# A change to a kernel

A Trainium2 kernel in Tile. Each change is traced through the code before it is run; then its result is given, and at the end why.

## The inputs

From the reference program:

~~~python
D_MODEL = 1024
BATCH = 1
SEQ = 1024
DEPTH = 2
N_MIXERS = 2
N_CONV_LAYERS = (DEPTH + 1) // 2
N_ATTN_LAYERS = DEPTH // 2
WIDTH = D_MODEL
N_PROJ = 4
CONV_K = 3
N_DIFF_HEADS = 8
HEAD_DIM = 64
V_DIM = 2 * HEAD_DIM
N_MAPS = 2 * N_DIFF_HEADS
NUM_BUCKETS = 32
MAX_EXACT = NUM_BUCKETS // 2
REL_MAX_DIST = 128
Q_BLOCK = 128
RMS_EPS = 1e-6
kernel_name = "hybrid_shortconv_diffattn_trunk"
_drawn_inputs = setup_inputs
def setup_inputs(seed: int = 0) -> dict:
    key = jax.random.key(seed)
    ks = jax.random.split(key, 13)
    f32 = jnp.float32
    x = jax.random.normal(ks[0], (BATCH, SEQ, D_MODEL), f32)
    norm_g = 1.0 + 0.02 * jax.random.normal(ks[1], (DEPTH, D_MODEL), f32)
    w_in = jax.random.normal(ks[2], (DEPTH, D_MODEL, N_PROJ * WIDTH), f32) * D_MODEL ** -0.5
    w_out = jax.random.normal(ks[3], (DEPTH, WIDTH, D_MODEL), f32) * WIDTH ** -0.5
    conv_w = jax.random.normal(ks[4], (N_CONV_LAYERS, WIDTH, CONV_K), f32) * CONV_K ** -0.5
    lambda_q1 = 0.1 * jax.random.normal(ks[5], (N_ATTN_LAYERS, HEAD_DIM), f32)
    lambda_k1 = 0.1 * jax.random.normal(ks[6], (N_ATTN_LAYERS, HEAD_DIM), f32)
    lambda_q2 = 0.1 * jax.random.normal(ks[7], (N_ATTN_LAYERS, HEAD_DIM), f32)
    lambda_k2 = 0.1 * jax.random.normal(ks[8], (N_ATTN_LAYERS, HEAD_DIM), f32)
    subln_g = 1.0 + 0.02 * jax.random.normal(ks[9], (N_ATTN_LAYERS, V_DIM), f32)
    rel_bias = 0.5 * jax.random.normal(ks[10], (NUM_BUCKETS, N_MAPS), f32)
    final_g = 1.0 + 0.02 * jax.random.normal(ks[11], (D_MODEL,), f32)
    return {"x": x, "norm_g": norm_g, "w_in": w_in, "w_out": w_out, "conv_w": conv_w,
            "lambda_q1": lambda_q1, "lambda_k1": lambda_k1, "lambda_q2": lambda_q2,
            "lambda_k2": lambda_k2, "subln_g": subln_g, "rel_bias": rel_bias,
            "final_g": final_g}
def setup_inputs(seed=0):
    import zlib
    import numpy as np
    out = dict(_drawn_inputs(seed))
    spreads = {}
    factors = {'lambda_q1': 64.0,
     'lambda_q2': 3.051,
     'lambda_k2': 4.731,
     'subln_g': 21.768,
     'final_g': 8.003}
    for name, (base, spread) in spreads.items():
        noise = np.random.default_rng([zlib.crc32(name.encode()), seed]).standard_normal(out[name].shape)
        drawn = base * np.exp(spread * noise) if base else spread * noise
        out[name] = __import__('jax').numpy.asarray(drawn.astype(out[name].dtype))
    for name, factor in factors.items():
        out[name] = (out[name] * factor).astype(out[name].dtype)
    return out
~~~

## The kernel

This version passes the check below.

~~~python
import math
from contextlib import ExitStack
import numpy as np
import concourse.bass as bass
import concourse.tile as tile
from concourse import mybir
from concourse._compat import with_exitstack
from concourse.masks import make_identity
F32 = mybir.dt.float32
F32R = mybir.dt.float32r
F16 = mybir.dt.float16
AF = mybir.ActivationFunctionType
ALU = mybir.AluOpType
AX = mybir.AxisListType.X
PSUM = bass.MemoryType.PSUM
DRAM = bass.MemoryType.DRAM
P = 128
D = 1024
S = 1024
KC = D // P
NH = 8
HD = 64
NMAPS = 16
NBUCK = 32
EPS = 1e-6
LAM_INIT = 0.8 - 0.6 * math.exp(-0.3)
MASK = -3.0e38
STRIP = 384
class Ring:
    def __init__(self, pool, tags):
        self.pool, self.tags, self.n = pool, tags, 0
    def tile(self, shape, dtype, name):
        tag = self.tags[self.n % len(self.tags)]
        self.n += 1
        return self.pool.tile(shape, dtype, tag=tag, name=name)
@with_exitstack
def trunk(ctx: ExitStack, tc: tile.TileContext, a: dict, out: bass.AP):
    nc = tc.nc
    V, A, G, T = nc.vector, nc.scalar, nc.gpsimd, nc.tensor
    dma = nc.sync.dma_start
    def f(t):
        return t.bitcast(F32)
    const = ctx.enter_context(tc.tile_pool(name="const", bufs=1))
    xp = ctx.enter_context(tc.tile_pool(name="xp", bufs=KC))
    wp = ctx.enter_context(tc.tile_pool(name="wp", bufs=1))
    sl = ctx.enter_context(tc.tile_pool(name="sl", bufs=1))
    sm = ctx.enter_context(tc.tile_pool(name="sm", bufs=1))
    dram = ctx.enter_context(tc.tile_pool(name="dram", bufs=1, space=DRAM))
    psm = ctx.enter_context(tc.tile_pool(name="psm", bufs=2, space=PSUM))
    pss = ctx.enter_context(tc.tile_pool(name="pss", bufs=2, space=PSUM))
    psa = ctx.enter_context(tc.tile_pool(name="psa", bufs=2, space=PSUM))
    WARM = 10
    def ring(name, n):
        return Ring(sl, [f"{name}{i}" for i in range(n)])
    r_k, r_q, r_v, r_v1, r_z = ring("k", 4), ring("q", 5), ring("v", 4), ring("u", 2), ring("z", 2)
    r_p1, r_p2, r_at = ring("pa", 2), ring("pb", 2), ring("at", 4)
    y_tags = r_k.tags + r_q.tags + r_v.tags + r_v1.tags + r_at.tags[:1]
    free = r_z.tags + r_p1.tags + r_p2.tags + r_at.tags[1:]
    g_sb = const.tile([P, 2, KC], F32, name="g_sb")
    dma(out=g_sb, in_=a["norm_g"])
    ident = const.tile([P, P], F32, name="ident")
    ident16 = const.tile([P, P], F16, name="ident16")
    ones_r = const.tile([P, P], F32R, name="ones_r")
    ones = f(ones_r)
    neghalf = const.tile([P, KC], F32, name="neghalf")
    cw = const.tile([P, KC, 3], F32, name="cw")
    fg = const.tile([P, KC], F32, name="fg")
    gsub = const.tile([P, 1], F32, name="gsub")
    rcol = const.tile([P, KC], F32, name="rcol")
    r_bc = const.tile([P, S], F32, name="r_bc")
    def constants():
        make_identity(nc, ident)
        V.tensor_copy(out=ident16, in_=ident)
        V.memset(neghalf, 1.0)
        V.tensor_copy(out=ones_r, in_=neghalf[:, 0:1].to_broadcast([P, P]))
        V.memset(neghalf, -0.5)
        dma(out=cw, in_=a["conv_w"])
        V.tensor_scalar(out=cw, in0=cw, scalar1=0.5, scalar2=None, op0=ALU.mult)
        dma(out=fg, in_=a["final_g"])
        dma(out=gsub, in_=a["subln_g"])
        V.tensor_scalar(out=gsub, in0=gsub, scalar1=0.5 * (1.0 - LAM_INIT), scalar2=None, op0=ALU.mult)
    zero = sl.tile([P, 512], F16, tag=free[0], name="zero")
    V.memset(zero, 0.0)
    warm = psa.tile([P, 512], F32, tag="av", name="warm")
    for i in range(WARM):
        T.matmul(warm, lhsT=zero[:, :P], rhs=zero, start=True, stop=True)
    def unit(src, dst=None, raw=None, lo=None):
        wr = wp.tile([P, D], F32, tag="wr", bufs=1, name="wr") if raw is None else raw
        dma(out=wr, in_=src)
        wh, wl = dst or [wp.tile([P, D], F32R, tag=t, bufs=2, name=t) for t in ("wh", "wl")]
        with tc.high_priority():
            A.activation(out=wh, in_=wr, func=AF.Copy)
            (lo or G).tensor_tensor(out=wl, in0=wr, in1=f(wh), op=ALU.subtract)
        return wh, wl
    def mm3(ps, wh, wl, rh, rl, ranges, ks=range(KC)):
        for k in ks:
            s = slice(k * P, (k + 1) * P)
            for w, r in ((wh, rh), (wh, rl), (wl, rh)):
                for o, t, n in ranges:
                    T.matmul(ps[:, o:o + n], lhsT=w[:, s], rhs=r[k][:, t:t + n],
                             start=(k == 0 and r is rh and w is wh), stop=(k == KC - 1 and w is wl))
    HALF = (slice(0, 512), slice(512, 1024))
    FULL = ((0, 0, 512), (512, 512, 512))
    def new_x():
        xh = [xp.tile([P, S], F32R, tag="xh", name=f"xh{k}") for k in range(KC)]
        xl = [xp.tile([P, S], F32R, tag="xl", name=f"xl{k}") for k in range(KC)]
        return xh, xl
    def norm_cols(sqs, n, rdst):
        cps = psa.tile([P, 512], F32, tag="av", name="cps")
        for b in range(n):
            for i, sq in enumerate(sqs):
                T.matmul(cps[:, b:b + 1], lhsT=sq[:, b * P:(b + 1) * P], rhs=ones[:, 0:1],
                         start=(i == 0), stop=(i == len(sqs) - 1))
        ms = const.tile([P, KC], F32, tag="ms", bufs=1, name="ms")
        V.tensor_scalar(out=ms[:, :n], in0=cps[:, :n], scalar1=1.0 / D, scalar2=EPS, op0=ALU.mult, op1=ALU.add)
        G.tensor_tensor(out=rdst, in0=ms[:, :n], in1=neghalf[:, :n], op=ALU.pow)
    def norm_rows(rsrc, dst, n, tag):
        for b0 in range(0, n, 4):
            nb = min(4, n - b0)
            dg = sl.tile([P, nb, P], F32, tag=tag, name="dg")
            V.tensor_tensor(out=dg, in0=ident.unsqueeze(1).to_broadcast([P, nb, P]),
                            in1=rsrc[:, b0:b0 + nb].unsqueeze(2).to_broadcast([P, nb, P]), op=ALU.mult)
            bps = psa.tile([P, 512], F32, tag="av", name="bps")
            T.matmul(bps[:, :nb * P], lhsT=ones, rhs=dg.rearrange("p a b -> p (a b)"), start=True, stop=True)
            A.activation(out=dst[:, b0 * P:(b0 + nb) * P], in_=bps[:, :nb * P], func=AF.Copy)
        return bps
    x2d = dram.tile([KC, P, S], F32, name="x2d")
    yd = dram.tile([NH, 2, P, 512], F32, name="yd")
    stripd = dram.tile([NMAPS, STRIP], F32, name="stripd")
    t_r2, t_acc, t_sq, t_v, t_xr, t_t = free[0], free[1], free[2], free[3], free[4:6], free[6:8]
    r_xr, r_t = Ring(sl, t_xr), Ring(sl, t_t)
    xh, xl = new_x()
    w3 = [(sl.tile([P, D], F32R, tag=y_tags[7 + 3 * u], name="w3h"),
           sl.tile([P, D], F32R, tag=y_tags[8 + 3 * u], name="w3l"),
           sl.tile([P, D], F32, tag=y_tags[9 + 3 * u], name="w3r")) for u in range(3)]
    ps3 = [[(pss.tile([P, 1024], F32, tag="sc", name="big"), FULL)],
           [(pss.tile([P, 1024], F32, tag="sc", name="big"), FULL)],
           [(psm.tile([P, 512], F32, tag="mm", name="mm"), ((0, 0, 512),)),
            (psm.tile([P, 512], F32, tag="mm", name="mm"), ((0, 512, 512),))]]
    acc = sl.tile([P, S], F32, tag=t_acc, name="acc")
    xrs = {}
    def pieces(k):
        return HALF if k == 0 else (slice(0, S),)
    def load_x(k):
        xrs[k] = r_xr.tile([P, S], F32, name="xr")
        for s in pieces(k):
            dma(out=xrs[k][:, s], in_=a["xT"][k][:, s])
    def split_x(k):
        xr = xrs.pop(k)
        for s in pieces(k):
            V.tensor_scalar(out=xh[k][:, s], in0=xr[:, s], scalar1=g_sb[:, 0, k:k + 1], scalar2=None, op0=ALU.mult)
            V.scalar_tensor_tensor(out=xl[k][:, s], in0=xr[:, s], scalar=g_sb[:, 0, k:k + 1], in1=f(xh[k])[:, s],
                                   op0=ALU.mult, op1=ALU.subtract)
        if k == 0:
            A.activation(out=acc, in_=xr, func=AF.Square)
            return
        sq = sl.tile([P, S], F32, tag=t_sq, name="sq")
        A.activation(out=sq, in_=xr, func=AF.Square)
        G.tensor_tensor(out=acc, in0=acc, in1=sq, op=ALU.add)
    for k2 in range(0, KC, 2):
        s2 = slice(k2 * P, (k2 + 2) * P)
        for u, (wh, wl, wr) in enumerate(w3):
            dma(out=wr[:, s2], in_=a["w_in0"][u][:, s2])
            if u == 0:
                load_x(k2)
        load_x(k2 + 1)
        for u, (wh, wl, wr) in enumerate(w3):
            A.activation(out=wh[:, s2], in_=wr[:, s2], func=AF.Copy)
            G.tensor_tensor(out=wl[:, s2], in0=wr[:, s2], in1=f(wh)[:, s2], op=ALU.subtract)
        for k in (k2, k2 + 1):
            split_x(k)
            for (wh, wl, _), pts in zip(w3, ps3):
                for pt, rng in pts:
                    mm3(pt, wh, wl, xh, xl, rng, ks=(k,))
        if k2 == 0:
            constants()
    norm_cols([acc], KC, rcol)
    norm_rows(rcol, r_bc, KC, t_acc)
    r2 = sl.tile([P, S], F32, tag=t_r2, name="r2")
    V.tensor_tensor(out=r2, in0=r_bc, in1=r_bc, op=ALU.mult)
    yh = [sl.tile([P, S], F32R, tag=y_tags[2 * k], name=f"yh{k}") for k in range(KC)]
    yl = [sl.tile([P, S], F32R, tag=y_tags[2 * k + 1], name=f"yl{k}") for k in range(KC)]
    for c in range(KC):
        ps = {}
        for gi, gname in enumerate("cuzb"):
            if c == 0 and gi < 3:
                ps[gname] = [pt[:, o:o + 512] for pt, rng in ps3[gi] for o, _, _ in rng]
            else:
                wh, wl = unit(a["w_in0"][4 * c + gi])
                pt = pss.tile([P, 1024], F32, tag="sc", name="big")
                mm3(pt, wh, wl, xh, xl, FULL)
                ps[gname] = [pt[:, s] for s in HALF]
            if gname == "c":
                crs = []
                for i, s in enumerate(HALF):
                    cr = sm.tile([P, 512], F32, tag="hi", bufs=2, name="cr")
                    if c == 0:
                        A.activation(out=cr, in_=ps["c"][i], func=AF.Copy)
                    else:
                        V.tensor_tensor(out=cr, in0=ps["c"][i], in1=r2[:, s], op=ALU.mult)
                    crs.append(cr)
            elif gname == "u":
                v = sl.tile([P, S], F32, tag=t_v, name="v")
                for i, s in enumerate(HALF):
                    V.tensor_tensor(out=v[:, s], in0=ps["u"][i], in1=crs[i], op=ALU.mult)
                if c == 0:
                    V.tensor_tensor(out=v, in0=v, in1=r2, op=ALU.mult)
                t = r_t.tile([P, S], F32, name="t")
                G.tensor_scalar(out=t, in0=v, scalar1=cw[:, c, 2:3], scalar2=0.0, op0=ALU.mult, op1=ALU.add)
                for j in (1, 2):
                    V.scalar_tensor_tensor(out=t[:, j:], in0=v[:, :S - j], scalar=cw[:, c, 2 - j:3 - j],
                                           in1=t[:, j:], op0=ALU.mult, op1=ALU.add)
            elif gname == "z":
                zs = []
                for i, s in enumerate(HALF):
                    zr = sm.tile([P, 512], F32, tag="lo", bufs=2, name="zr")
                    V.tensor_tensor(out=zr, in0=ps["z"][i], in1=r_bc[:, s], op=ALU.mult)
                    th = sm.tile([P, 512], F32, tag=("dgh", "dgl")[i], name="th")
                    A.activation(out=th, in_=zr, func=AF.Tanh, scale=0.5)
                    V.scalar_tensor_tensor(out=th, in0=th, scalar=1.0, in1=zr, op0=ALU.add, op1=ALU.mult)
                    G.tensor_tensor(out=th, in0=th, in1=r_bc[:, s], op=ALU.mult)
                    zs.append(th)
                for i, s in enumerate(HALF):
                    G.tensor_tensor(out=t[:, s], in0=t[:, s], in1=zs[i], op=ALU.mult)
            else:
                for i, s in enumerate(HALF):
                    V.tensor_tensor(out=t[:, s], in0=ps["b"][i], in1=t[:, s], op=ALU.mult)
                A.activation(out=yh[c], in_=t, func=AF.Copy)
                V.tensor_tensor(out=yl[c], in0=t, in1=f(yh[c]), op=ALU.subtract)
    rb = sl.tile([NBUCK, NMAPS], F32, tag=t_r2, name="rb")
    dma(out=rb, in_=a["rel_bias"])
    oh = sl.tile([NBUCK, 256], F32, tag=t_sq, name="oh")
    dma(out=oh, in_=a["onehot"])
    bias_ps = psa.tile([P, 512], F32, tag="av", name="bias_ps")
    T.matmul(bias_ps[:NMAPS, :256], lhsT=rb, rhs=oh, start=True, stop=True)
    strip = sl.tile([NMAPS, STRIP], F32, tag=t_v, name="strip")
    V.memset(strip[:, :P - 1], MASK)
    V.tensor_copy(out=strip[:, P - 1:P + 255], in_=bias_ps[:NMAPS, :256])
    V.memset(strip[:, P + 255:], 0.0)
    dma(out=stripd, in_=strip)
    lq = sl.tile([P, 4, HD], F32, tag=t_r2, name="lq")
    dma(out=lq, in_=a["lam"].unsqueeze(0).partition_broadcast(P))
    lp = sl.tile([P, 2, HD], F32, tag=t_v, name="lp")
    V.tensor_tensor(out=lp, in0=lq[:, 0:4:2, :], in1=lq[:, 1:4:2, :], op=ALU.mult)
    ls = const.tile([P, 2], F32, name="ls")
    V.reduce_sum(out=ls, in_=lp, axis=AX)
    le = const.tile([P, 2], F32, name="le")
    A.activation(out=le, in_=ls, func=AF.Exp)
    lam = const.tile([P, 1], F32, name="lam")
    V.tensor_tensor(out=lam, in0=le[:, 0:1], in1=le[:, 1:2], op=ALU.subtract)
    V.tensor_scalar(out=lam, in0=lam, scalar1=LAM_INIT, scalar2=None, op0=ALU.add)
    lab = const.tile([P, 1], F32, name="lab")
    V.scalar_tensor_tensor(out=lab, in0=lam, scalar=-1.0, in1=lam, op0=ALU.mult, op1=ALU.max)
    V.tensor_scalar(out=lab, in0=lab, scalar1=1.0, scalar2=None, op0=ALU.add)
    V.reciprocal(out=lab, in_=lab)
    cc = const.tile([P, 1], F32, name="cc")
    V.tensor_scalar(out=cc, in0=lab, scalar1=2.0 ** 14, scalar2=None, op0=ALU.mult)
    nlam = const.tile([P, 1], F32, name="nlam")
    V.tensor_scalar(out=nlam, in0=lam, scalar1=-1.0, scalar2=None, op0=ALU.mult)
    ec2 = const.tile([P, 1], F32, name="ec2")
    V.tensor_scalar(out=ec2, in0=cc, scalar1=cc, scalar2=EPS, op0=ALU.mult, op1=ALU.mult)
    V.tensor_scalar(out=ec2, in0=ec2, scalar1=1e-37, scalar2=None, op0=ALU.max)
    xh, xl = new_x()
    acc = sl.tile([P, S], F32, tag=t_acc, name="acc")
    for d in range(KC):
        wh, wl = unit(a["w_out0"][d])
        xr = r_xr.tile([P, S], F32, name="xr")
        dma(out=xr, in_=a["xT"][d])
        pt = pss.tile([P, 1024], F32, tag="sc", name="big")
        mm3(pt, wh, wl, yh, yl, FULL)
        x2 = r_t.tile([P, S], F32, name="x2")
        V.tensor_tensor(out=x2, in0=pt, in1=xr, op=ALU.add)
        A.activation(out=xh[d], in_=x2, func=AF.Copy, scale=g_sb[:, 1, d:d + 1])
        V.scalar_tensor_tensor(out=xl[d], in0=x2, scalar=g_sb[:, 1, d:d + 1], in1=f(xh[d]),
                               op0=ALU.mult, op1=ALU.subtract)
        dma(out=x2d[d], in_=x2)
        if d == 0:
            A.activation(out=acc, in_=x2, func=AF.Square)
        else:
            sq = sl.tile([P, S], F32, tag=t_sq, name="sq")
            A.activation(out=sq, in_=x2, func=AF.Square)
            if d < KC - 1:
                G.tensor_tensor(out=acc, in0=acc, in1=sq, op=ALU.add)
    norm_cols([acc, sq], KC, rcol)
    norm_rows(rcol, r_bc, KC, t_acc)
    heads = [dict() for _ in range(NH)]
    def proj(src, halves=(0, 1)):
        wh, wl = unit(src)
        for half in halves:
            s = HALF[half]
            pt = psm.tile([P, 512], F32, tag="mm", name="mm")
            mm3(pt, wh, wl, xh, xl, ((0, s.start, 512),))
            yield half, s, pt
    def proj_z(h, keep=None):
        for half, s, pt in proj(a["w_in1"][2 * NH + h]):
            with tc.high_priority():
                zr = sm.tile([P, 512], F32, tag="tq", name="zr")
                V.tensor_tensor(out=zr, in0=pt, in1=r_bc[:, s], op=ALU.mult)
            th = sm.tile([P, 512], F32, tag="hi", bufs=2, name="th") if keep is None else keep[:, s]
            A.activation(out=th, in_=zr, func=AF.Tanh, scale=0.5)
            V.scalar_tensor_tensor(out=th, in0=th, scalar=1.0, in1=zr, op0=ALU.add, op1=ALU.mult)
            if keep is None:
                o = heads[h]["o"]
                G.tensor_tensor(out=o[:, s], in0=o[:, s], in1=th, op=ALU.mult)
                dma(out=yd[h, half], in_=o[:, s])
    def proj_qk(h, kind):
        if kind == "k":
            kt = heads[h]["k"] = [r_k.tile([P, S], F32R, name="kt") for m in range(2)]
        else:
            heads[h]["q"] = {}
        for half, s, pt in proj(a["w_in1"][(NH if kind == "k" else 0) + h], dict.fromkeys(g // 2 for g in order(h))):
            with tc.high_priority():
                tq = sm.tile([P, 512], F32, tag="tq", name="tq")
                if kind == "k":
                    V.scalar_tensor_tensor(out=tq, in0=pt, scalar=HD ** -0.5, in1=r_bc[:, s],
                                           op0=ALU.mult, op1=ALU.mult)
                else:
                    V.tensor_tensor(out=tq, in0=pt, in1=r_bc[:, s], op=ALU.mult)
                hi = sm.tile([P, 512], F32R, tag="hi", bufs=2, name="hi")
                lo = sm.tile([P, 512], F32R, tag="lo", bufs=2, name="lo")
                A.activation(out=hi, in_=tq, func=AF.Copy)
                G.tensor_tensor(out=lo, in0=tq, in1=f(hi), op=ALU.subtract)
            if kind == "k":
                for m in range(2):
                    ms = slice(m * HD, (m + 1) * HD)
                    dma(out=f(kt[m])[0:HD, s], in_=f(hi)[ms])
                    dma(out=f(kt[m])[HD:P, s], in_=f(lo)[ms])
                continue
            for g in (g for g in order(h) if g // 2 == half):
                qt = r_q.tile([P, 2, 2, 256], F32R, name="qt")
                heads[h]["q"][g] = qt
                ts = slice((g % 2) * 256, (g % 2 + 1) * 256)
                for m in range(2):
                    ms = slice(m * HD, (m + 1) * HD)
                    dma(out=f(qt)[0:HD, m, 0, :], in_=f(hi)[ms, ts])
                    dma(out=f(qt)[HD:P, m, 0, :], in_=f(lo)[ms, ts])
                    dma(out=f(qt)[0:HD, m, 1, :], in_=f(lo)[ms, ts])
                    dma(out=f(qt)[HD:P, m, 1, :], in_=f(hi)[ms, ts])
    def proj_v(j):
        vt = heads[2 * j]["v"] = heads[2 * j + 1]["v"] = []
        ws = [unit(a["w_v"][j, i]) for i in range(2)]
        for tp in range(KC // 2):
            if tp % 2 == 0:
                ring = r_v1 if tp else r_v
                vt.append([ring.tile([P, 4, 256], F32R, name="vt") for part in range(2)])
            vh, vl = (t[:, 2 * (tp % 2):2 * (tp % 2) + 2, :] for t in vt[tp // 2])
            pt = psm.tile([P, 2, 256], F32, tag="mm", name="mm")
            for i in range(2):
                ts = slice((2 * tp + i) * P, (2 * tp + i + 1) * P)
                for k in range(KC):
                    wh, wl = ws[k // 4]
                    kk = slice((k % 4) * 256, (k % 4 + 1) * 256)
                    T.matmul(pt[:, i, :], lhsT=xh[k][:, ts], rhs=wh[:, kk], start=(k == 0), stop=False)
                    T.matmul(pt[:, i, :], lhsT=xh[k][:, ts], rhs=wl[:, kk], start=False, stop=False)
                    T.matmul(pt[:, i, :], lhsT=xl[k][:, ts], rhs=wh[:, kk], start=False, stop=(k == KC - 1))
            with tc.high_priority():
                tv = sm.tile([P, 2, 256], F32, tag="tq", name="tv")
                V.tensor_tensor(out=tv, in0=pt, in1=rcol[:, 2 * tp:2 * tp + 2].unsqueeze(2).to_broadcast([P, 2, 256]),
                                op=ALU.mult)
                A.activation(out=vh, in_=tv, func=AF.Copy)
                G.tensor_tensor(out=vl, in0=tv, in1=f(vh), op=ALU.subtract)
    def scores(h, g, qi):
        hd = heads[h]
        qb = 2 * g + qi
        L = (qb + 1) * P
        n = 768 if qb == 4 else max(256, L)
        st = sm.tile([P, 2], F32, tag="st", bufs=4, name="st")
        p1_ = r_p1.tile([P, S], F32, name="p1")
        p2_ = r_p2.tile([P, S], F32, name="p2")
        for m, pm in enumerate((p1_, p2_)):
            sc = pss.tile([P, 1024], F32, tag="sc", name="sc")
            qt = hd["q"][g]
            kt = hd["k"][m]
            for c0 in range(0, n, 512):
                c1_ = min(n, c0 + 512)
                for var in range(2):
                    T.matmul(sc[:, c0:c1_], lhsT=qt[:, m, var, qi * P:(qi + 1) * P], rhs=kt[:, c0:c1_],
                             start=(var == 0), stop=(var == 1))
            near = slice(max(0, L - 256), L)
            nw = min(256, L)
            V.tensor_tensor(out=sc[:, near], in0=sc[:, near], in1=hd["bias"][m][:, nw - 1::-1], op=ALU.add)
            nm = sm.tile([P, 1], F32, tag="nm", bufs=4, name="nm")
            V.tensor_reduce(out=nm, in_=sc[:, :L], axis=AX, op=ALU.max, negate=True)
            A.activation(out=pm[:, :L], in_=sc[:, :L], func=AF.Exp, bias=nm, accum_out=st[:, m:m + 1])
        cs = sm.tile([P, 2], F32, tag="cs", bufs=2, name="cs")
        V.reciprocal(out=cs, in_=st)
        V.tensor_scalar(out=cs[:, 1:2], in0=cs[:, 1:2], scalar1=st[:, 0:1], scalar2=nlam, op0=ALU.mult, op1=ALU.mult)
        V.tensor_scalar(out=cs[:, 0:1], in0=cs[:, 0:1], scalar1=cc, scalar2=None, op0=ALU.mult)
        V.scalar_tensor_tensor(out=p1_[:, :L], in0=p2_[:, :L], scalar=cs[:, 1:2], in1=p1_[:, :L],
                               op0=ALU.mult, op1=ALU.add)
        p16 = p2_.bitcast(F16)
        ah, al = p16[:, :S], p16[:, S:]
        A.activation(out=ah[:, :L], in_=p1_[:, :L], func=AF.Copy, scale=cs[:, 0:1])
        V.scalar_tensor_tensor(out=al[:, :L], in0=p1_[:, :L], scalar=cs[:, 0:1], in1=ah[:, :L],
                               op0=ALU.mult, op1=ALU.subtract)
        hd["a", qb] = (ah, al)
    def transposes(h, g, qi, kg):
        hd = heads[h]
        qb = 2 * g + qi
        if qi == 0 and kg == 0:
            hd["at", g] = [[r_at.tile([P, 4, 256], F32R, name="at") for i in range(2)]
                           for _ in range(g // 2 + 1)]
        ats = hd["at", g]
        q0 = qi * P
        nb = min(4, qb + 1 - 4 * kg)
        tp = psa.tile([P, 2, 512], F16, tag="av", name="tr")
        for i, src in enumerate(hd["a", qb]):
            for b in range(nb):
                kb = 4 * kg + b
                T.transpose(tp[:, i, b * P:(b + 1) * P], in_=src[:, kb * P:(kb + 1) * P],
                            identity=ident16)
        for i in range(2):
            dst = ats[kg][i][:, 0:nb, q0:q0 + P]
            srcv = tp[:, i, :nb * P].rearrange("p (b q) -> p b q", q=P)
            with tc.high_priority():
                if (qb + kg + i) % 3 == 0:
                    V.tensor_copy(out=dst, in_=srcv)
                else:
                    A.activation(out=dst, in_=srcv, func=AF.Copy)
        kb = qb + 1
        if qi == 0 and kb // 4 == kg:
            for i in range(2):
                G.memset(f(ats[kg][i])[:, kb % 4, 0:P], 0.0)
    def values(h, g):
        hd = heads[h]
        es = slice((h % 2) * P, (h % 2 + 1) * P)
        ats = hd["at", g]
        av = psa.tile([P, 512], F32, tag="av", name="av")
        nk = 2 * g + 2
        for kb in range(nk):
            th, tl = (t[:, kb % 4, :] for t in ats[kb // 4])
            vh, vl = (t[:, kb % 4, es] for t in hd["v"][kb // 4])
            T.matmul(av[:, :256], lhsT=vh, rhs=th, start=(kb == 0), stop=False)
            T.matmul(av[:, :256], lhsT=vh, rhs=tl, start=False, stop=False)
            T.matmul(av[:, :256], lhsT=vl, rhs=th, start=False, stop=(kb == nk - 1))
        if "o" not in hd:
            hd["o"] = r_z.tile([P, S], F32, name="o")
        with tc.high_priority():
            A.activation(out=hd["o"][:, g * 256:(g + 1) * 256], in_=av[:, :256], func=AF.Copy)
    def head_norm(h, half):
        o = heads[h]["o"][:, HALF[half]]
        sq = sm.tile([P, 512], F32, tag="dgh", name="sqo")
        A.activation(out=sq, in_=o, func=AF.Square)
        cps = psa.tile([P, 512], F32, tag="av", name="ops")
        for i in range(4):
            T.matmul(cps[:, i:i + 1], lhsT=sq[:, i * P:(i + 1) * P], rhs=ones[:, 0:1], start=True, stop=True)
        rr = sm.tile([P, 4], F32, tag="rr", bufs=2, name="rr")
        V.tensor_scalar(out=rr, in0=cps[:, 0:4], scalar1=1.0 / P, scalar2=ec2, op0=ALU.mult, op1=ALU.add)
        G.tensor_tensor(out=rr, in0=rr, in1=neghalf[:, 0:4], op=ALU.pow)
        rh = sm.tile([P, 4], F32R, tag="rh", bufs=2, name="rh")
        G.tensor_copy(out=rh, in_=rr)
        G.tensor_tensor(out=rr, in0=rr, in1=f(rh), op=ALU.subtract)
        dgs = []
        for src, tag in ((f(rh), "dgh"), (rr, "dgl")):
            dg = sm.tile([P, 4, P], F32R, tag=tag, name="dg")
            G.tensor_tensor(out=dg, in0=ident.unsqueeze(1).to_broadcast([P, 4, P]),
                            in1=src.unsqueeze(2).to_broadcast([P, 4, P]), op=ALU.mult)
            dgs.append(dg.rearrange("p a b -> p (a b)"))
        yield
        bps = psa.tile([P, 512], F32, tag="av", name="ops")
        for i, dg in enumerate(dgs):
            T.matmul(bps, lhsT=ones_r, rhs=dg, start=(i == 0), stop=(i == 1))
        V.scalar_tensor_tensor(out=o, in0=bps, scalar=gsub, in1=o, op0=ALU.mult, op1=ALU.mult)
        yield
    norms = []
    def attention(h):
        heads[h]["bias"] = [sm.tile([P, 256], F32, tag="bias", bufs=3, name="bias") for m in range(2)]
        for m, bias in enumerate(heads[h]["bias"]):
            src = stripd[2 * h + m:2 * h + m + 1, :]
            dma(out=bias, in_=bass.AP(src.tensor, src.offset, [[1, P], [1, 256]]))
        for i, g in enumerate(order(h)):
            for qi in range(2):
                scores(h, g, qi)
                for kg in range(g // 2 + 1):
                    transposes(h, g, qi, kg)
            if i % 2 == 0 and norms:
                next(norms.pop())
            values(h, g)
            if i % 2:
                norms.append(head_norm(h, g // 2))
                next(norms[-1])
    AHEAD = 4000
    def order(h):
        return (3, 2, 1, 0) if h in DESC else (0, 1, 2, 3)
    DESC = (1, 3, 5)
    proj_qk(0, "k")
    proj_qk(0, "q")
    proj_v(0)
    for h in range(NH):
        with tc.high_priority(offset=AHEAD):
            attention(h)
        if h + 1 < NH:
            proj_qk(h + 1, "k")
            proj_qk(h + 1, "q")
        if h > 0:
            proj_z(h - 1)
        if h % 2 and h + 1 < NH:
            proj_v((h + 1) // 2)
    L7 = NH - 1
    next(norms.pop())
    sz7 = r_k.tile([P, S], F32, name="sz7")
    proj_z(L7, sz7)
    o7 = heads[L7]["o"]
    yh, yl = new_x()
    r_yr = Ring(sl, [r_k.tags[1], r_q.tags[r_q.n % 5]])
    def split_y(h, half, yr):
        s = HALF[half]
        A.activation(out=yh[h][:, s], in_=yr, func=AF.Copy)
        G.tensor_tensor(out=yl[h][:, s], in0=yr, in1=f(yh[h])[:, s], op=ALU.subtract)
    def fetch_y(half, r_yr):
        s = HALF[half]
        for h in range(L7):
            if h % 2 == 0:
                yr2 = r_yr.tile([P, 2, 512], F32, name="yr")
            dma(out=yr2[:, h % 2, :], in_=yd[h, half])
            split_y(h, half, yr2[:, h % 2, :])
        G.tensor_tensor(out=o7[:, s], in0=o7[:, s], in1=sz7[:, s], op=ALU.mult)
        split_y(L7, half, o7[:, s])
    def out_part(t0, n, x3s):
        ts = slice(t0, t0 + n)
        acc = sm.tile([P, n], F32, tag="tq", name="acc") if n == 512 else sm.tile([P, n], F32, tag="bias", bufs=3, name="acc")
        for d in range(KC):
            wh, wl = out_unit(d)
            xr = sm.tile([P, n], F32, tag="hi", bufs=2, name="xr")
            dma(out=xr, in_=x2d[d][:, ts])
            pt = psm.tile([P, 512], F32, tag="mm", name="mm")
            mm3(pt, wh, wl, yh, yl, ((0, t0, n),))
            with tc.high_priority():
                V.tensor_tensor(out=x3s[d], in0=pt[:, :n], in1=xr, op=ALU.add)
            if d == 0:
                A.activation(out=acc, in_=x3s[d], func=AF.Square)
            else:
                sq = sm.tile([P, n], F32, tag="dgh", name="sq")
                A.activation(out=sq, in_=x3s[d], func=AF.Square)
                if d < KC - 1:
                    G.tensor_tensor(out=acc, in0=acc, in1=sq, op=ALU.add)
            A.activation(out=x3s[d], in_=x3s[d], func=AF.Copy, scale=fg[:, d:d + 1])
        return acc, sq
    def finish(t0, n, x3s, accs):
        nb = n // P
        rc = const.tile([P, 4], F32, tag="rc", bufs=2, name="rc")
        norm_cols(accs, nb, rc[:, :nb])
        rps = norm_rows(rc, r_bc[:, t0:t0 + n], nb, r_p1.tags[0])
        for d in range(KC):
            if t0 + n == S and d % 3 < 2:
                V.tensor_tensor(out=x3s[d], in0=x3s[d], in1=rps[:, :n], op=ALU.mult)
            else:
                G.tensor_tensor(out=x3s[d], in0=x3s[d], in1=r_bc[:, t0:t0 + n], op=ALU.mult)
            dma(out=out[d][:, t0:t0 + n], in_=x3s[d])
    def x3_tiles(tags, n):
        x3s = []
        for tag in tags:
            x3 = sl.tile([P, 1024 // n, n], F32, tag=tag, name="x3")
            x3s += [x3[:, i, :] for i in range(1024 // n)]
        return x3s
    fetch_y(0, r_yr)
    q7 = [r_q.tags[(r_q.n + 1 + i) % 5] for i in range(4)]
    wtags = [None] * 4 + q7 + r_k.tags[2:] + r_at.tags + r_p2.tags
    wo = []
    def out_unit(d):
        if d == len(wo):
            dst = None if d < 2 else [sl.tile([P, D], F32R, tag=t, name="wo") for t in wtags[2 * d:2 * d + 2]]
            raw = r_yr.tile([P, D], F32, name="wr") if d % 2 else None
            wo.append(unit(a["w_out1"][d], dst, raw, G))
        return wo[d]
    x3a = x3_tiles(r_v.tags[:2] + r_z.tags[:1], 512)
    x3a += [sm.tile([P, 512], F32, tag="lo", bufs=2, name="x3") for _ in range(2)]
    accs = out_part(0, 512, x3a)
    fetch_y(1, r_yr)
    finish(0, 512, x3a, accs)
    for t0, tags in ((512, r_v.tags[2:]), (768, r_v1.tags)):
        x3b = x3_tiles(tags, 256)
        finish(t0, 256, x3b, out_part(t0, 256, x3b))
def _onehot():
    d = np.arange(256)
    large = 16 + (np.log(np.maximum(d, 1).astype(np.float32) / np.float32(16))
                  / np.float32(math.log(8.0)) * np.float32(16)).astype(np.int32)
    b = np.where(d < 16, d, np.minimum(large, NBUCK - 1))
    m = np.zeros((NBUCK, 256), np.float32)
    m[b, np.arange(256)] += 1.0
    m[NBUCK - 1] -= 1.0
    return m
def _layout(i):
    c = np.ascontiguousarray
    w_in, w_out = np.asarray(i["w_in"]), np.asarray(i["w_out"])
    w0 = w_in[0].reshape(KC, P, 4, KC, P)[:, :, [1, 2, 3, 0]]
    w1 = w_in[1].reshape(KC, P, 4, KC, P)
    ar = {
        "xT": c(np.asarray(i["x"])[0].T).reshape(KC, P, S),
        "w_in0": c(w0.transpose(3, 2, 1, 0, 4)).reshape(32, P, D),
        "w_in1": c(w1[:, :, [0, 1, 3]].transpose(2, 3, 1, 0, 4)).reshape(24, P, D),
        "w_v": c(w_in[1][:, 2 * D:3 * D].reshape(2, 4, P, 4, 256).transpose(3, 0, 2, 1, 4)).reshape(4, 2, P, D),
        "w_out0": c(w_out[0].reshape(KC, P, KC, P).transpose(2, 1, 0, 3)).reshape(KC, P, D),
        "w_out1": c(w_out[1].reshape(KC, P, KC, P).transpose(2, 1, 0, 3)).reshape(KC, P, D),
        "norm_g": c(np.asarray(i["norm_g"]).reshape(2, KC, P).transpose(2, 0, 1)),
        "final_g": c(np.asarray(i["final_g"]).reshape(KC, P).T),
        "conv_w": c(np.asarray(i["conv_w"])[0].reshape(KC, P, 3).transpose(1, 0, 2)),
        "subln_g": c(np.asarray(i["subln_g"])[0].reshape(P, 1)),
        "rel_bias": c(np.asarray(i["rel_bias"])),
        "lam": c(np.stack([np.asarray(i[n])[0] for n in ("lambda_q1", "lambda_k1", "lambda_q2", "lambda_k2")])),
        "onehot": _onehot(),
    }
    return ar
def kernel(**inputs):
    import concourse.bacc as bacc
    from concourse.bass_utils import run_bass_kernel_spmd as run
    nc = bacc.Bacc("TRN2", target_bir_lowering=False, num_devices=1)
    arrays, aps = {}, {}
    for name, arr in _layout(inputs).items():
        arrays[f"in_{name}"] = arr
        aps[name] = nc.dram_tensor(f"in_{name}", arr.shape, mybir.dt.from_np(arr.dtype), kind="ExternalInput").ap()
    out = nc.dram_tensor("out_T", (KC, P, S), F32, kind="ExternalOutput").ap()
    with tile.TileContext(nc, schedule_with_timeline_sim=True) as tc:
        trunk(tc, aps, out)
    r = run(nc, [arrays], core_ids=[0])
    got = np.asarray(r.results[0]["out_T"]).reshape(D, S)
    return np.ascontiguousarray(got.T).reshape(1, S, D)
~~~

## The check

Each version is built for the chip and then run in the instruction-level simulator with its race detector on. The run must end, and the outputs must be finite and agree with the reference within bounds. A version can fail by a data race, a semaphore race, a deadlock, NaN or inf, wrong values, a read of memory that it has not written, or a refusal by the build. The simulator fills memory that was never written with NaN and refuses most reads of bytes that still belong to an earlier tile. Tile gives a tile its slot at its first write; tiles of one tag take their slots in the order in which the code first writes them, while other ready work may be reordered; a deadlock over slots is found when the kernel is built.

## Change 1, to the kernel above

~~~diff
--- before.py
+++ after.py
@@ -52,14 +52,13 @@
     WARM = 10
     def ring(name, n):
         return Ring(sl, [f"{name}{i}" for i in range(n)])
-    r_k, r_q, r_v, r_v1, r_z = ring("k", 4), ring("q", 5), ring("v", 4), ring("u", 2), ring("z", 2)
-    r_p1, r_p2, r_at = ring("pa", 2), ring("pb", 2), ring("at", 4)
-    y_tags = r_k.tags + r_q.tags + r_v.tags + r_v1.tags + r_at.tags[:1]
-    free = r_z.tags + r_p1.tags + r_p2.tags + r_at.tags[1:]
+    r_k, r_q, r_v, r_z = ring("k", 4), ring("q", 5), ring("v", 4), ring("z", 2)
+    r_p1, r_p2, r_w = ring("pa", 6), ring("pb", 3), ring("w", 1)
+    y_tags = r_k.tags + r_q.tags + r_v.tags + r_p2.tags
+    free = r_z.tags + r_p1.tags + r_w.tags
     g_sb = const.tile([P, 2, KC], F32, name="g_sb")
     dma(out=g_sb, in_=a["norm_g"])
     ident = const.tile([P, P], F32, name="ident")
-    ident16 = const.tile([P, P], F16, name="ident16")
     ones_r = const.tile([P, P], F32R, name="ones_r")
     ones = f(ones_r)
     neghalf = const.tile([P, KC], F32, name="neghalf")
@@ -70,7 +69,6 @@
     r_bc = const.tile([P, S], F32, name="r_bc")
     def constants():
         make_identity(nc, ident)
-        V.tensor_copy(out=ident16, in_=ident)
         V.memset(neghalf, 1.0)
         V.tensor_copy(out=ones_r, in_=neghalf[:, 0:1].to_broadcast([P, P]))
         V.memset(neghalf, -0.5)
@@ -337,13 +335,28 @@
                     dma(out=f(qt)[0:HD, m, 1, :], in_=f(lo)[ms, ts])
                     dma(out=f(qt)[HD:P, m, 1, :], in_=f(hi)[ms, ts])
     def proj_v(j):
-        vt = heads[2 * j]["v"] = heads[2 * j + 1]["v"] = []
+        vh, vl = (r_v.tile([P, KC, 256], F16, name="vt") for part in range(2))
         ws = [unit(a["w_v"][j, i]) for i in range(2)]
+        nps = psa.tile([P, 512], F32, tag="av", name="nps")
+        for i in range(2):
+            sqw = r_w.tile([P, 4, 256], F32R, name="sqw")
+            for k in range(4):
+                A.activation(out=sqw[:, k, :], in_=f(ws[i][0])[:, k * 256:(k + 1) * 256], func=AF.Square,
+                             scale=g_sb[:, 1, 4 * i + k:4 * i + k + 1])
+            for k in range(4):
+                T.matmul(nps[:, :256], lhsT=ones_r, rhs=sqw[:, k, :], start=(i + k == 0), stop=(i * k == 3))
+        srow = sm.tile([P, 256], F32, tag="srow", name="srow")
+        V.tensor_scalar(out=srow, in0=nps[:, :256], scalar1=2.0 ** -18, scalar2=1e-37, op0=ALU.mult, op1=ALU.max)
+        G.tensor_tensor(out=srow, in0=srow, in1=neghalf[:, 0:1].to_broadcast([P, 256]), op=ALU.pow)
+        sd = r_w.tile([P, 2, P], F32, name="sd")
+        G.tensor_tensor(out=sd, in0=srow.rearrange("p (a b) -> p a b", b=P),
+                        in1=ident.unsqueeze(1).to_broadcast([P, 2, P]), op=ALU.mult)
+        us = sm.tile([P, 2], F32, tag="us", bufs=2, name="us")
+        V.reduce_sum(out=us, in_=sd, axis=AX)
+        V.reciprocal(out=us, in_=us)
+        for h in (2 * j, 2 * j + 1):
+            heads[h]["v"] = vh, vl, us[:, h % 2:h % 2 + 1]
         for tp in range(KC // 2):
-            if tp % 2 == 0:
-                ring = r_v1 if tp else r_v
-                vt.append([ring.tile([P, 4, 256], F32R, name="vt") for part in range(2)])
-            vh, vl = (t[:, 2 * (tp % 2):2 * (tp % 2) + 2, :] for t in vt[tp // 2])
             pt = psm.tile([P, 2, 256], F32, tag="mm", name="mm")
             for i in range(2):
                 ts = slice((2 * tp + i) * P, (2 * tp + i + 1) * P)
@@ -353,12 +366,14 @@
                     T.matmul(pt[:, i, :], lhsT=xh[k][:, ts], rhs=wh[:, kk], start=(k == 0), stop=False)
                     T.matmul(pt[:, i, :], lhsT=xh[k][:, ts], rhs=wl[:, kk], start=False, stop=False)
                     T.matmul(pt[:, i, :], lhsT=xl[k][:, ts], rhs=wh[:, kk], start=False, stop=(k == KC - 1))
+            bs = slice(2 * tp, 2 * tp + 2)
             with tc.high_priority():
                 tv = sm.tile([P, 2, 256], F32, tag="tq", name="tv")
-                V.tensor_tensor(out=tv, in0=pt, in1=rcol[:, 2 * tp:2 * tp + 2].unsqueeze(2).to_broadcast([P, 2, 256]),
-                                op=ALU.mult)
-                A.activation(out=vh, in_=tv, func=AF.Copy)
-                G.tensor_tensor(out=vl, in0=tv, in1=f(vh), op=ALU.subtract)
+                for i in range(2):
+                    V.scalar_tensor_tensor(out=tv[:, i, :], in0=pt[:, i, :], scalar=rcol[:, 2 * tp + i:2 * tp + i + 1],
+                                           in1=srow, op0=ALU.mult, op1=ALU.mult)
+                A.activation(out=vh[:, bs, :], in_=tv, func=AF.Copy)
+                G.tensor_tensor(out=vl[:, bs, :], in0=tv, in1=vh[:, bs, :], op=ALU.subtract)
     def scores(h, g, qi):
         hd = heads[h]
         qb = 2 * g + qi
@@ -389,54 +404,28 @@
         V.scalar_tensor_tensor(out=p1_[:, :L], in0=p2_[:, :L], scalar=cs[:, 1:2], in1=p1_[:, :L],
                                op0=ALU.mult, op1=ALU.add)
         p16 = p2_.bitcast(F16)
-        ah, al = p16[:, :S], p16[:, S:]
-        A.activation(out=ah[:, :L], in_=p1_[:, :L], func=AF.Copy, scale=cs[:, 0:1])
-        V.scalar_tensor_tensor(out=al[:, :L], in0=p1_[:, :L], scalar=cs[:, 0:1], in1=ah[:, :L],
-                               op0=ALU.mult, op1=ALU.subtract)
-        hd["a", qb] = (ah, al)
-    def transposes(h, g, qi, kg):
-        hd = heads[h]
-        qb = 2 * g + qi
-        if qi == 0 and kg == 0:
-            hd["at", g] = [[r_at.tile([P, 4, 256], F32R, name="at") for i in range(2)]
-                           for _ in range(g // 2 + 1)]
-        ats = hd["at", g]
-        q0 = qi * P
-        nb = min(4, qb + 1 - 4 * kg)
-        tp = psa.tile([P, 2, 512], F16, tag="av", name="tr")
-        for i, src in enumerate(hd["a", qb]):
-            for b in range(nb):
-                kb = 4 * kg + b
-                T.transpose(tp[:, i, b * P:(b + 1) * P], in_=src[:, kb * P:(kb + 1) * P],
-                            identity=ident16)
-        for i in range(2):
-            dst = ats[kg][i][:, 0:nb, q0:q0 + P]
-            srcv = tp[:, i, :nb * P].rearrange("p (b q) -> p b q", q=P)
-            with tc.high_priority():
-                if (qb + kg + i) % 3 == 0:
-                    V.tensor_copy(out=dst, in_=srcv)
-                else:
-                    A.activation(out=dst, in_=srcv, func=AF.Copy)
-        kb = qb + 1
-        if qi == 0 and kb // 4 == kg:
-            for i in range(2):
-                G.memset(f(ats[kg][i])[:, kb % 4, 0:P], 0.0)
+        ah, al = p16[:, :L], p16[:, L:2 * L]
+        A.activation(out=ah, in_=p1_[:, :L], func=AF.Copy, scale=cs[:, 0:1])
+        V.scalar_tensor_tensor(out=al, in0=p1_[:, :L], scalar=cs[:, 0:1], in1=ah, op0=ALU.mult, op1=ALU.subtract)
+        at = p1_.bitcast(F16).rearrange("p (b q) -> p b q", q=P)
+        dma(out=at[:, :2 * qb + 2, :], in_=p16[:, :2 * L], transpose=True)
+        hd["at", qb] = at
     def values(h, g):
         hd = heads[h]
         es = slice((h % 2) * P, (h % 2 + 1) * P)
-        ats = hd["at", g]
+        vh, vl, us = hd["v"]
         av = psa.tile([P, 512], F32, tag="av", name="av")
-        nk = 2 * g + 2
-        for kb in range(nk):
-            th, tl = (t[:, kb % 4, :] for t in ats[kb // 4])
-            vh, vl = (t[:, kb % 4, es] for t in hd["v"][kb // 4])
-            T.matmul(av[:, :256], lhsT=vh, rhs=th, start=(kb == 0), stop=False)
-            T.matmul(av[:, :256], lhsT=vh, rhs=tl, start=False, stop=False)
-            T.matmul(av[:, :256], lhsT=vl, rhs=th, start=False, stop=(kb == nk - 1))
+        for qi in range(2):
+            qb = 2 * g + qi
+            at = hd["at", qb]
+            for kb in range(qb + 1):
+                for v, r in ((vh, kb), (vh, qb + 1 + kb), (vl, kb)):
+                    T.matmul(av[:, qi * P:(qi + 1) * P], lhsT=v[:, kb, es], rhs=at[:, r, :],
+                             start=(kb == 0 and r == 0 and v is vh), stop=(kb == qb and v is vl))
         if "o" not in hd:
             hd["o"] = r_z.tile([P, S], F32, name="o")
         with tc.high_priority():
-            A.activation(out=hd["o"][:, g * 256:(g + 1) * 256], in_=av[:, :256], func=AF.Copy)
+            A.activation(out=hd["o"][:, g * 256:(g + 1) * 256], in_=av[:, :256], func=AF.Copy, scale=us)
     def head_norm(h, half):
         o = heads[h]["o"][:, HALF[half]]
         sq = sm.tile([P, 512], F32, tag="dgh", name="sqo")
@@ -471,8 +460,6 @@
         for i, g in enumerate(order(h)):
             for qi in range(2):
                 scores(h, g, qi)
-                for kg in range(g // 2 + 1):
-                    transposes(h, g, qi, kg)
             if i % 2 == 0 and norms:
                 next(norms.pop())
             values(h, g)
@@ -482,7 +469,7 @@
     AHEAD = 4000
     def order(h):
         return (3, 2, 1, 0) if h in DESC else (0, 1, 2, 3)
-    DESC = (1, 3, 5)
+    DESC = ()
     proj_qk(0, "k")
     proj_qk(0, "q")
     proj_v(0)
@@ -555,7 +542,7 @@
         return x3s
     fetch_y(0, r_yr)
     q7 = [r_q.tags[(r_q.n + 1 + i) % 5] for i in range(4)]
-    wtags = [None] * 4 + q7 + r_k.tags[2:] + r_at.tags + r_p2.tags
+    wtags = [None] * 4 + r_v.tags[:2] + q7 + r_k.tags[2:] + r_w.tags + r_p2.tags
     wo = []
     def out_unit(d):
         if d == len(wo):
@@ -563,12 +550,12 @@
             raw = r_yr.tile([P, D], F32, name="wr") if d % 2 else None
             wo.append(unit(a["w_out1"][d], dst, raw, G))
         return wo[d]
-    x3a = x3_tiles(r_v.tags[:2] + r_z.tags[:1], 512)
+    x3a = x3_tiles(r_v.tags[2:] + r_z.tags[:1], 512)
     x3a += [sm.tile([P, 512], F32, tag="lo", bufs=2, name="x3") for _ in range(2)]
     accs = out_part(0, 512, x3a)
     fetch_y(1, r_yr)
     finish(0, 512, x3a, accs)
-    for t0, tags in ((512, r_v.tags[2:]), (768, r_v1.tags)):
+    for t0, tags in ((512, r_p1.tags[1:3]), (768, r_p1.tags[3:5])):
         x3b = x3_tiles(tags, 256)
         finish(t0, 256, x3b, out_part(t0, 256, x3b))
 def _onehot():
~~~

### Trace

1. Hunks in order.
- Rings: k4, q5, v4, z2, pa6, pb3, w1 replace k4, q5, v4, u2, z2, pa2, pb2, at4. `y_tags` and `free` are re-formed.
- `ident16` and its copy go.
- `proj_v`: V in two F16 `[P, 8, 256]` tiles; new `nps` (psa "av"), `sqw` and `sd` (ring w), `srow` and `us` (sm).
- `scores`: packed F16 halves and a DMA transpose into `p1_`. `transposes` goes.
- `values`: 128-column groups, and `scale=us`.
- `DESC = ()`.
- Tail: new `wtags`, x3a on v2, v3, z0, x3b on pa1..pa4.

2. Ring counts. New: 4+5+4+2+6+3+1 = 25 tags; old: 4+5+4+2+2+2+2+4 = 25. `y_tags` = 4+5+4+3 = 16, and `yl[7]` uses index 15. `free` = 2+6+1 = 9, read up to `free[6:8]`. w3 takes y_tags 7..15. Every index exists, and the sl pool stays at 25 x 4096 = 102400 B.

3. V scaling. `unit` 0 carries chunks 0..3 and unit 1 chunks 4..7, matching `4 * i + k`. The start flag is true only at i=k=0. The stop flag `i * k == 3` is true only at i=1, k=3. `ones_r` and `sqw` are both F32R, and ACT writes `sqw` as F32R before the matmul. `nps` holds the squared norm of each weighted column on all partitions. `srow` = (norm² · 2^-18)^-0.5 = 512/norm. Can V overflow F16? The normalised row has length at most 32, so |v| ≤ 32·512 = 16384, below 65504. That suspicion fails.

4. Undoing the scale. `sd` masks `srow` with the identity in two 128-column halves. The reduce gives `us[p, a]` = srow[a·128+p], then the reciprocal. In `values` the output partition is e of head h, and `us[:, h % 2:h % 2 + 1]` selects that half. `ec2` sees the same magnitude as before. F32R rounding of `sqw` cancels, because the same `srow` scales and unscales.

5. Slots in `proj_v`. Ring w has one slot: sqw(0) is read by four matmuls, then sqw(1), then `sd`, each consumer depending on nothing later. `nps` precedes attention(h+1)'s "av" tiles in code; its weights wait only for earlier projections. V pairs alternate v0,v1 and v2,v3, so j=2 waits for heads 0 and 1, earlier in code. `us` has two buffers and follows the same rule. No cycle.

6. `scores`. For qb=0, L=128: ah is F16 columns 0..127, al 128..255; the transpose covers 2 blocks. For qb=3, L=512: 1024 columns, 8 blocks. For qb=7, L=1024: 2048 columns, 16 blocks, the full 4096 B. `p2_` is consumed by the combine before `ah` overwrites it. `p1_` is read by both ah and al before the DMA writes over it; these are tracked accesses to the tiles. Data is 2-byte, 128 partitions, destination SBUF, issued from SP as the Trainium skill's "DMA: Bandwidth & Descriptors" page requires. All transposes come from that one stream, so the two-stream corruption does not arise. Whether the builder maps source blocks onto a `[P, blocks, P]` output is not printed here; the shapes agree in element count and natural order.

7. `values`. For qb=0: vh with row 0, vh with row 1, vl with row 0. For qb=7 the largest row is 8+7 = 15, which was written. The start flag fires once per qi: at row 0 with vh. The qi=1 start clears bank bits, but group qi=0 is already complete and its data stays. Does causality survive? Blocks above qb are never read, and MASK makes the diagonal's upper part zero. The old zero memset is therefore no longer needed.

8. V evacuation. `scalar_tensor_tensor` has one PSUM tensor, a `[P,1]` scalar and SBUF `srow`: legal. `bs` covers blocks 2tp, 2tp+1; tp=3 fills 6 and 7. Pool reads only SBUF.

9. Tail. `wtags` = 4+2+4+2+1+3 = 16, enough for d=7. After 32 q tiles, yr uses q2 and q7 = q3,q4,q0,q1. Head 7's K occupies k2,k3, sz7 k0, yr k1. x3a has 3·2+2 = 8 tiles; each x3b has 2·4 = 8. `norm_rows` uses pa0, apart from pa1..pa4. The v2,v3 slots free after attention(7), earlier in code. Nothing collides. `DESC = ()` gives ascending order everywhere, with matching `proj_qk` keys.

10. Space, which must be added in bytes.
- xp: 2·8·4096 = 65536.
- wp: 5·4096 = 20480.
- sl: 102400.
- sm large: hi 4096, lo 4096, dgh, dgl and tq 6144, bias 3072 = 17408; `srow` adds 1024.
- sm small, each slot padded to 32 B: st 128, nm 128, cs 64, rr 64, rh 64, `us` 64 = 512. sm = 18944.
- const, padded: g_sb 64, ident 512, ones_r 512, neghalf 32, cw 96, fg 32, gsub 32, rcol 32, r_bc 4096, ms 32, seven scalars 224, rc 64 = 5728.
- Total: 65536+20480+102400+18944+5728 = 213088.

11. The limit. The Trainium skill's SBUF page gives 224 KiB less a 16 KiB descriptor carveout, about 208 KiB = 212992 B. The new total exceeds it by 96 B. The old total was 213088 − 1024 − 64 + 256 = 212256, which fits with 736 B left. The change adds 1088 B and frees 256 B, a net 832 B.

12. How firm is this? With no padding the sum is 212472 and fits by 520 B. With padding per tag rather than per slot it is 212736 and fits too. The stated rule is padding of each SBUF tile to 32 B per partition, which gives the overflow.

13. Weighing. Arithmetic, slot order, flags, lifetimes and the tail close. The remaining exposures are both in the build: the pool total, over by 96 B under per-slot padding, and the three-dimensional transpose output. The space refusal comes before any simulated instruction. The forecast is a build refusal for lack of SBUF, with real uncertainty from padding and the exact limit. If it builds, the riskiest access is the transpose into `p1_`, closed by its tracked dependence on the ah and al instructions.

Verdict before the run: the build refuses it (chance of passing: 45 in 100).

### Result

The version was refused by the build.

~~~text
ValueError: Not enough space for pool "sm" with 18.5 kb per partition, max_allocated=0 in MemoryType.SB. There was 18.25 kb per partition left
  Pool allocated at kernel.py:47
  line 601, in kernel: trunk(tc, aps, out)
~~~

## Trying a fix

Steps 10 and 11 found it. The message's 18.5 kb is step 10's 18944 B for "sm", against 18.25 kb left, so the shortfall printed is 0.25 kb, not 96 B. `srow`'s own 1024 B slot set it off; a repair must reuse a slot whose users finish before `proj_v`.

~~~diff
--- before.py
+++ after.py
@@ -346,5 +346,5 @@
             for k in range(4):
                 T.matmul(nps[:, :256], lhsT=ones_r, rhs=sqw[:, k, :], start=(i + k == 0), stop=(i * k == 3))
-        srow = sm.tile([P, 256], F32, tag="srow", name="srow")
+        srow = sm.tile([P, 256], F32, tag="bias", bufs=3, name="srow")
         V.tensor_scalar(out=srow, in0=nps[:, :256], scalar1=2.0 ** -18, scalar2=1e-37, op0=ALU.mult, op1=ALU.max)
         G.tensor_tensor(out=srow, in0=srow, in1=neghalf[:, 0:1].to_broadcast([P, 256]), op=ALU.pow)
~~~

Pool "sm" drops by 1024 B to 17.5 kb, under the 18.25 kb left. `srow` matches the `bias` slots in size; its wait is on bias tiles of earlier heads, and the next head's bias waits only for `proj_v`, earlier in code, so no slot cycle arises. No bias tile is held over a suspended `head_norm`. The main risk is the transpose with a three-dimensional output, which the refusal hid. Chance of passing: 72 in 100.

The patched version passed the check.

The run confirms that the pools fit and that this slot order and the transpose output are accepted; the patched version was not run on a chip. It cures the fault and may give up overlap of `srow` with bias loads. That a repair "must reuse a slot whose users finish before `proj_v`" is false: one larger `r_w` tile, in a slot that `proj_v` itself uses, could hold `srow` and `sd`. "waits only for `proj_v`" is false: earlier heads' bias tiles share those three slots. "No bias tile is held over a suspended `head_norm`" is false too: the `head_norm` started at `i` = 1 stays suspended while the scores at `i` = 2 read the same head's bias tiles. This does no harm, because `head_norm` takes no tile of the tag `bias`.

## Why change 1 failed

The language's rule decides the case: each tag of an SBUF pool keeps its own `bufs` slots, and tile sizes are padded. Before the change `sm` took 17856 B. Removing `ident16` gave back only 256 B, and in `const`, while the change added `srow` and `us` to `sm`. Under the tag `bias` the same 1024 B take no slot of their own, and `sm` falls to 17920 B.

On a chip. The build refuses this version, so no program exists and nothing reaches a chip.

The trace in hindsight. The forecast was right, for the right cause; steps 10 and 11 decided it. Some figures are false. Step 11's "exceeds it by 96 B", repeated in step 13, is false: the message gives 256 B. By step 10's sums the other pools leave 212992 − 194144 = 18848 B, against the message's 18688 B; the printed text does not explain the remaining 160 B. It follows that step 11's "736 B left" for the old kernel is too high, likely 576 B, and that step 12's "fits by 520 B" is too high too. The message's pool size settles step 12's doubt in favour of padding per slot. The transpose output left open in steps 6 and 13 stands unchanged in the patched version, so the builder and simulator accept it there.

To carry over. When a change adds a tag to a nearly full SBUF pool, sum that pool with every slot padded and compare it with what the other pools leave; memory freed in another pool may be smaller than what the new tag takes.
